# A change to a kernel

A Trainium2 kernel in raw Bass. Each change is traced through the code before it is run; then its result is given, and at the end why.

## The inputs

From the reference program:

~~~python
D_MODEL = 1024
BATCH = 1
SEQ = 1024
DEPTH = 1
DEC_BATCH = 8
DEC_SEQ = 8
PAST_LEN = 1024
PAGE_SIZE = 128
N_HEADS = 8
HEAD_DIM = 64
V_DIM = 2 * HEAD_DIM
QK_WIDTH = N_HEADS * 2 * HEAD_DIM
ATTN_WIDTH = N_HEADS * V_DIM
POOL_WINDOWS = (2, 4, 8, 16)
N_POOL_GROUPS = len(POOL_WINDOWS)
POOL_WIDTH = 1024
POOL_GROUP = POOL_WIDTH // N_POOL_GROUPS
POOL_BUF = max(POOL_WINDOWS) - 1
D_FF = 2816
CONV_W = 3
FFN_BUF = CONV_W - 1
Q_BLOCK = 128
EPS = 1e-6
NEG = -1e30
IN_WIDTH = 2 * QK_WIDTH + ATTN_WIDTH + POOL_WIDTH + 2 * D_MODEL
SPLITS = (QK_WIDTH, 2 * QK_WIDTH, 2 * QK_WIDTH + ATTN_WIDTH,
          2 * QK_WIDTH + ATTN_WIDTH + POOL_WIDTH,
          2 * QK_WIDTH + ATTN_WIDTH + POOL_WIDTH + D_MODEL)
kernel_name = "diffattn_pool_gated_hybrid_step"
~~~

The reference program's inputs, by name, type and shape:

~~~text
x_prompt: float32 [1, 1024, 1024]
x_sample: float32 [8, 8, 1024]
cache_k: float32 [1, 80, 128, 8, 128]
cache_v: float32 [1, 80, 128, 8, 128]
state_pool: float32 [1, 8, 15, 1024]
state_ffn_conv: float32 [1, 8, 2, 5632]
page_table: int32 [8, 8]
norm_mix: float32 [1, 1024]
w_in: float32 [1, 1024, 6144]
q_norm: float32 [1, 2, 64]
k_norm: float32 [1, 2, 64]
lambda_q1: float32 [1, 64]
lambda_k1: float32 [1, 64]
lambda_q2: float32 [1, 64]
lambda_k2: float32 [1, 64]
head_norm: float32 [1, 8, 128]
w_pool: float32 [1, 4, 256, 256]
pool_scale: float32 [1, 4, 256]
w_attn_branch: float32 [1, 1024, 1024]
w_pool_branch: float32 [1, 1024, 1024]
w_out: float32 [1, 1024, 1024]
norm_ffn: float32 [1, 1024]
w_up: float32 [1, 1024, 5632]
conv_w: float32 [1, 3, 5632]
conv_b: float32 [1, 5632]
w_down: float32 [1, 2816, 1024]
~~~

## The kernel

This version passes the check below. Parts that the changes do not touch are left out, as marked.

~~~python
from contextlib import ExitStack
import concourse.bass as bass
from concourse import mybir
F32 = mybir.dt.float32
F32R = mybir.dt.float32r
I32 = mybir.dt.int32
ALU = mybir.AluOpType
ACT = mybir.ActivationFunctionType
AX = mybir.AxisListType
P = 128
EPS = 1e-6
NEG = -1e30
# ... lines 13 to 19 left out
):
    D = x_prompt.shape[2]
    KT = D // P
    SEQ = x_prompt.shape[1]
    NB, NS = x_sample.shape[0], x_sample.shape[1]
    NSAMP = NB * NS
    TOK = SEQ + NSAMP
    QT = SEQ // P
    TT = QT + 1
# ... lines 29 to 35 left out
    NG, GW = w_pool.shape[1], w_pool.shape[2]
# ... lines 37 to 41 left out
    CW = 3 * P
    CHUNKS = [(0, CW), (CW, CW), (2 * CW, TOK - 2 * CW)]
# ... lines 44 to 51 left out
    def at(name, shape, dt, offset):
        n = 4
        for s in shape[1:]:
            n *= s
        assert offset >= base and offset + n <= X_END, (name, offset + n - X_END)
        return nc.alloc_sbuf_tensor_at(name, shape, dt, offset=offset)
# ... lines 58 to 97 left out
    gain_fm = const("gain_fm", [P, 16])
    act_hi = at("act_hi", [P, KT, TOK], F32R, R1)
    act_lo = at("act_lo", [P, KT, TOK], F32R, R1 + R1_BYTES // 2)
# ... lines 101 to 124 left out
    with ctx:
        PS = ctx.enter_context(nc.psum_tensor("PS", [P, 8, 512], F32))
        scores_ps = PS[:, 0:4, :].rearrange("p (c b) n -> p c (b n)", c=2)
        PJ, B_PT, B_O = 4, 6, 7
        def sem(name):
            return ctx.enter_context(nc.semaphore(name))
# ... lines 131 to 203 left out
        def pe_project(e, n, slot, s, between, first=False):
# ... lines 205 to 222 left out
        def pe_qk_transposes(e, n, slot, g, use, parts=(0, 1)):
# ... lines 224 to 323 left out
        def act_split_w(e, m, slot, piece):
# ... lines 325 to 329 left out
            e.activation(w_hi[slot][:, a:b, :, :], w_raw[:, a:b, :, :], ACT.Copy).then_inc(w_head, 1)
        def act_evac_projection(e, n, slot, s, stored):
# ... lines 332 to 334 left out
            e.activation(raw[slot][0:rows(s), s, :], PS[0:rows(s), PJ + (slot + s) % 2, 0:3 * VD],
                         ACT.Copy).then_inc(pj_free, 1)
        def act_evac_qk(e, n, slot, g, use, parts=(0, 1)):
            for part in parts:
# ... lines 339 to 341 left out
                if g < 2:
                    e.activation(dst[slot][:, 3 * g * P:3 * g * P + w], PS[:, B_O, 0:w],
                                 ACT.Copy).then_inc(b7_free, 1)
                else:
                    e.activation(dst_s[:, bass.ds(n, 1), :], PS[:, B_O, 2 * P:w].unsqueeze(1), ACT.Copy)
                    e.activation(dst[slot][:, 3 * g * P:3 * g * P + w], PS[:, B_O, 0:w],
                                 ACT.Copy).then_inc(b7_free, 1)
        def act_evac_probs(e, h, s, g):
# ... lines 350 to 352 left out
            e.activation(PTs[(PT_AT[s] + g) % 2][:, 0:w], PS[:, B_PT, 0:w], ACT.Copy).then_inc(pt_free, 1)
# ... lines 354 to 361 left out
        def act_head(e, h, slot, proj, split, stored):
            for s in range(TT):
# ... lines 364 to 393 left out
                if s >= 1:
# ... lines 395 to 398 left out
                    e.activation(osb[:, s - 1, :], PS[:, B_O, 0:VD], ACT.Copy).then_inc(b7_free, 1)
# ... lines 400 to 406 left out
        def act_phase1(e):
# ... lines 408 to 413 left out
            for t in range(TT):
                for half in range(2):
                    e.wait_ge(tr_x, 2 * t + half + 1)
                    e.activation(act_hi[:, 4 * half:4 * half + 4, t * P:t * P + rows(t)],
                                 PS[:, 2 * (t % 2) + half, :].rearrange("p (a b) -> p a b", b=P)[:, :, 0:rows(t)],
                                 ACT.Copy).then_inc(hi_x, 1)
# ... lines 420 to 437 left out
        def dve_normalize_x(e, t):
            e.wait_ge(rstd_x, t + 1)
            e.scalar_tensor_tensor(out=xt[t % 3][0:rows(t), :], in0=xt[t % 3][0:rows(t), :],
                                   scalar=rst[0:rows(t), t % 4, 0:1], in1=gain_x[0:rows(t), :],
                                   op0=ALU.mult, op1=ALU.mult).then_inc(xn_x, 1)
        def dve_tail_x(e, t):
            for half in range(2):
                e.wait_ge(hi_x, 2 * t + half + 1)
                src = PS[:, 2 * (t % 2) + half, :].rearrange("p (a b) -> p a b", b=P)[:, :, 0:rows(t)]
                e.tensor_tensor(act_lo[:, 4 * half:4 * half + 4, t * P:t * P + rows(t)], src,
                                act_hi[:, 4 * half:4 * half + 4, t * P:t * P + rows(t)].bitcast(F32),
                                ALU.subtract).then_inc(lo_x, 1)
# ... lines 450 to 455 left out
        def dve_scale_qk(e, n, slot, g):
            e.wait_ge(rstd_qk, n * 3 + g + 1)
            src = raw[slot][:, 3 * g:3 * g + 3, 0:2 * VD].rearrange("p t (c d) -> p t c d", d=HD)
            e.tensor_tensor(src, src, rs[:, 0:12].rearrange("p (t c) -> p t c", t=3).unsqueeze(3)
                            .to_broadcast([P, 3, 4, HD]), ALU.mult).then_inc(scaled_qk, 1)
        def dve_max(e, step, h, s):
# ... lines 462 to 466 left out
            e.tensor_scalar(negm[:, s % 2, :], row_max[:, s % 2, :], -SCALE, None, ALU.mult).then_inc(negm_ready, 1)
        def dve_probs(e, step, h, s):
# ... lines 469 to 474 left out
            e.scalar_tensor_tensor(out=E[b][:, 0, 0:n], in0=E[b][:, 1, 0:n], scalar=rden[:, b, 1:2],
                                   in1=E[b][:, 0, 0:n], op0=ALU.mult, op1=ALU.add).then_inc(p_ready, 1)
# ... lines 477 to 538 left out
        def pool_gain_qk(e, n, slot, g):
            e.wait_ge(scaled_qk, n * 3 + g + 1)
            part = raw[slot][:, 3 * g:3 * g + 3, 0:2 * VD]
            e.tensor_tensor(part, part, gain_qk[:, :].unsqueeze(1).to_broadcast([P, 3, 2 * VD]),
                            ALU.mult).then_inc(gained_qk, 1)
        def pool_split_w(e, m, slot, piece):
            a, b = SPLITS[piece]
            e.wait_ge(w_head, m * 3 + piece + 1)
            e.tensor_tensor(w_lo[slot][:, a:b, :, :], w_raw[:, a:b, :, :],
                            w_hi[slot][:, a:b, :, :].bitcast(F32), ALU.subtract).then_inc(w_tail, 1)
# ... lines 549 to 621 left out
        def sp_load_w(e, m):
            for x in range(3):
                e.dma_start(w_raw[:, :, x, :], w_in_v[:, :, bass.ds(m * VD + x * D, VD)]).then_inc(w_ld, 16)
        def sp_store_kv(e, h, slot):
            e.wait_ge(gained_qk, h * 3 + 3)
            for dst_p, dst_s, x in ((k_prompt, k_sample, 1), (v_prompt, v_sample, 2)):
                e.dma_start(dst_p[0, 0][:, bass.ds(h, 1), :].rearrange("(t p) a d -> p t (a d)", p=P),
                            raw[slot][:, 0:QT, x * VD:(x + 1) * VD]).then_inc(kv_st[slot], 16)
                e.dma_start(dst_s[0][:, :, bass.ds(h, 1), :].rearrange("b q a d -> (b q) (a d)"),
                            raw[slot][0:NSAMP, QT, x * VD:(x + 1) * VD]).then_inc(kv_st[slot], 16)
# ... lines 632 to 636 left out
        def sp_phase1(e):
# ... lines 638 to 661 left out
            fm_load(e, 0, gate_cols(0), lambda: e.wait_ge(w_tail, 3 * NH))
# ... lines 663 to 669 left out
        R2U = R3 + fit(KT, TOK)
        R2 = R2U + fit(KT, TOK)
# ... lines 672 to 717 left out
        N_FILL = N_FP + KT
        N_U, N_GP, N_PL, N_PB, N_AB, N_UP = N_FILL, N_FILL + KT, 3 * KT, 4 * KT, 5 * KT, 6 * KT
# ... lines 720 to 728 left out
        def pe_chunk(e, p, between):
            n, c = divmod(p, NC)
            use = NH * TT + p
            if c == 0:
                e.wait_ge(fw_tail, n + 1)
            e.wait_ge(pj_free, use + 1)
            c0, cw = CHUNKS[c]
# ... lines 736 to 742 left out
        def act_chunk(e, p):
            n, c = divmod(p, NC)
            use = NH * TT + p
            c0, cw = CHUNKS[c]
# ... lines 747 to 752 left out
            e.activation(dst, PS[:, PJ + use % 2, 0:cw], ACT.Copy).then_inc(pj_free, 1)
            if c == NC - 1 and n + 2 <= N_U:
                fm_head(e, n + 2, n % 2)
# ... lines 756 to 759 left out
        def pool_chunk(e, p):
            n, c = divmod(p, NC)
            if c == NC - 1 and n + 2 <= N_U:
                fm_tail(e, n + 2, n % 2)
                e.wait_ge(fw_tail, n + 3)
        def sp_chunk(e, p):
            n, c = divmod(p, NC)
            if c == 0 and n >= 1 and n + 2 <= N_U:
                fm_load(e, n + 2, gate_cols(n + 2) if n + 2 < N_U else w_in_cols(COL_U))
# ... lines 769 to 773 left out
        def pe_key_page(e, b, j):
            g = b * NPG + j
            e.wait_ge(k_ld[g % RK], 16 * (g // RK + 1))
            for odd in range(2):
                idx = 2 * j + odd
                e.wait_ge(kt_copied, b * KT_PER + idx - 1 if idx else b * KT_PER)
# ... lines 780 to 785 left out
        def pe_page_scores(e, b, j):
# ... lines 787 to 789 left out
            for odd in range(2):
                idx = 2 * j + odd
                e.wait_ge(kt_copied, b * KT_PER + idx + 1)
                for q in range(HG):
                    ins = e.matmul(PS[4 * NS * q:4 * NS * (q + 1), B_S + j // HALF_PG, j % HALF_PG * PAGE:(j % HALF_PG + 1) * PAGE],
                                   queries(b, 2 * q + odd), ktp[idx % 4][:, q * PAGE:(q + 1) * PAGE],
                                   start=odd == 0, stop=odd == 1)
                ins.then_inc(sc_half, 1)
        def pe_new_scores(e, b):
            for odd in range(2):
                for q in range(HG):
                    h = 2 * q + odd
                    ins = e.matmul(PS[4 * NS * q:4 * NS * (q + 1), B_NEW, 0:NSAMP], queries(b, h), kT_s[:, h, :],
# ... lines 803 to 855 left out
        def act_store(e, b, par, h):
            e.dma_start(o_dram[bass.ds(SEQ + b * NS, NS), h * VD:(h + 1) * VD],
                        os_sb[par][h // 2 * 4 * NS + h % 2 * NS:, h % 2 * VD:(h % 2 + 1) * VD][0:NS, :]).then_inc(os_st[par], 16)
        def act_key_page(e, b, j):
            for odd in range(2):
                idx = 2 * j + odd
                e.wait_ge(kt_full, b * KT_PER + idx + 1)
                if b * KT_PER + idx >= 4:
                    e.wait_ge(sc_half, b * KT_PER + idx - 3)
                e.activation(ktp[idx % 4][:, :], PS[:, B_KT + odd, :], ACT.Copy).then_inc(kt_copied, 1)
        def act_sample_exp(e, b):
            par = b % 2
            e.wait_ge(snm_ready, b + 1)
            e.activation(es[par][:, 0:PASTK], PS[:, B_S:B_S + 2, :].rearrange("p a b -> p (a b)"), ACT.Exp,
                         bias=snm[:, par, :], scale=SCALE, accum_out=sden[:, par, 0:1])
            e.activation(es[par][:, PASTK:PASTK + NSAMP], s_new[:, par, :], ACT.Exp,
                         bias=snm[:, par, :], scale=SCALE, accum_out=sden[:, par, 1:2]).then_inc(es_done, 1)
        def act_take_values(e, b):
            e.wait_ge(os_st[b % 2], b // 2 * (16 * NH) + 1)
            e.wait_ge(os_full, b + 2)
            e.activation(os_sb[b % 2][:, :], PS[:, B_OS, 0:2 * VD], ACT.Copy).then_inc(os_copied, 1)
# ... lines 877 to 897 left out
        def dve_keys(e, step, b):
            par = b % 2
            e.wait_ge(sc_new, b + 1)
            e.tensor_tensor(s_new[:, par, :], PS[:, B_NEW, 0:NSAMP], window[:, NSAMP - NS - b * NS:2 * NSAMP - NS - b * NS],
# ... lines 902 to 909 left out
            e.tensor_scalar(snm[:, par, :], smax[:, par, 2:3], -SCALE, None, ALU.mult).then_inc(snm_ready, 1)
# ... lines 911 to 913 left out
            step(e.tensor_tensor(sden[:, par, 3:4], sden[:, par, 3:4], coef[:, :], ALU.mult))
            e.tensor_scalar(pick_r[par][:, :], pick[:, 0:NH * NS], sden[:, par, 3:4], None, ALU.mult).then_inc(pick_done, 1)
# ... lines 916 to 921 left out
        def dve_phase2(e, step):
            e.wait_ge(kt_full, 1)
            step(e.memset(window[:, :], NEG))
            step(e.tensor_copy(window[:, NSAMP - NS:NSAMP], new_mask[:, :]))
            for i in range(2):
                step(e.memset(es[i][:, PASTK + NSAMP:PASTK + PAGE], 0.0))
            step(e.memset(v_new[NSAMP:P, :], 0.0))
# ... lines 929 to 960 left out
        def sp_load_page(e, g, ring, sems, cache):
            page = e.value_load(pgt[0:1, g:g + 1], min_val=0, max_val=NPHYS - 1)
            e.dma_start(ring[g % len(ring)][:, :], cache[0, bass.ds(page, 1)].rearrange("a p h d -> (a p) (h d)")
# ... lines 964 to 972 left out
        def sp_load_new_values(e):
            e.dma_start(v_new[0:NSAMP, :], v_sample[0].rearrange("b q h d -> (b q) (h d)")).then_inc(vn_ld, 16)
        def after_first(j):
            return not (isinstance(j, int) and j == 0)
# ... lines 977 to 999 left out
                if step in CHUNK_AT:
                    sp_chunk(e, CHUNK_AT[step])
        r = Region(STREAM, RING)
        fw_raw = r("fw_raw", [P, KT, P])
        fw_hi, fw_lo, fw_at = [], [], []
        for i in range(2):
            fw_at.append(r.at)
# ... lines 1007 to 1013 stand in the diff
        sig_p = at("sig_p", [P, KT, TOK], F32, R3)
        UE = BUF + SEQ + NB * (BUF + NS)
        r = Region(R2U, R2)
        u_ext = [r(f"u_ext{i}", [P, UE]) for i in range(2)]
        u_sum = [r(f"u_sum{i}", [P, UE]) for i in range(2)]
        u_col = [r(f"u_col{i}", [P, NSAMP + BUF]) for i in range(2)]
        sp_rows = r("sp_rows", [NB * BUF, D])
        u_rows = r("u_rows", [NSAMP + BUF, D])
        gain_rows = at("gain_rows", [2 * KT, P], F32, RING + 2 * fit(D))
        r = Region(RING + fit(D), RING + 2 * fit(D))
        conv_rows = [r(f"conv_rows{i}", [4 * FT, P]) for i in range(2)]
        ffn_rows = r("ffn_rows", [P, 6, P])
# ... lines 1026 to 1031 stand in the diff
        st_col = [r(f"st_col{i}", [P, 4, 2 + 2 * NB]) for i in range(2)]
        fw_ld = sem("fw_ld")
        fw_head = sem("fw_head")
        fw_tail = sem("fw_tail")
        fm_full = sem("fm_full")
        fm_free = sem("fm_free")
        prep_ld = sem("prep_ld")
        sp_ld = sem("sp_ld")
# ... lines 1040 to 1043 left out
        pre_copied = sem("pre_copied")
        u_ready = sem("u_ready")
        d_done = sem("d_done")
        ucol_ready = sem("ucol_ready")
        ur_full = sem("ur_full")
        ur_copied = sem("ur_copied")
        ur_st = sem("ur_st")
        gp_done = sem("gp_done")
# ... lines 1052 to 1058 stand in the diff
        scaled_o = sem("scaled_o")
        o_tr = sem("o_tr")
        ot_done = sem("ot_done")
        o_head = sem("o_head")
        o_tail = sem("o_tail")
        sa_ld = [sem(f"sa_ld{i}") for i in range(2)]
        sa_done = sem("sa_done")
        m_sum = sem("m_sum")
# ... lines 1067 to 1072 left out
        def fm_done(e, n):
            e.wait_ge(fm_full, n + 3)
        def fm_parts(slot):
            b = 3 * slot
            return ((PS[:, b:b + 2, 0:CW], 0, 2 * CW), (PS[:, b + 2:b + 3, 0:TOK - 2 * CW], 2 * CW, TOK))
        def cols(tile, lo, hi):
            v = tile[:, lo:hi]
# ... lines 1080 to 1117 stand in the diff
                for kt in range(KT):
                    for w, x, first, last in ((fw_hi, hi, True, False), (fw_hi, lo, False, False), (fw_lo, hi, False, True)):
                        ins = e.matmul(PS[:, 3 * slot + c, 0:cw], w[slot][:, kt, :], x[:, kt, c0:c0 + cw],
                                       start=first and kt == 0, stop=last and kt == KT - 1)
            ins.then_inc(fm_full, 1)
        def pairs(e, n0, body):
            with e.Fori(0, KT // 2) as i:
                for slot in range(2):
                    body(n0 + i * 2 + slot, i * 2 + slot, slot)
        def o_index(idx):
            return QT if idx == 0 else idx - 1
        def pe_o_transposes(e, idx, n_rows):
            e.wait_ge(scaled_o, idx + 1)
            for half in range(2):
                e.wait_ge(ot_done, idx * 2)
                for j in range(4):
                    h = 4 * half + j
                    ins = e.transpose(PS[:, 6 + half, j * P:j * P + n_rows], o_tile[0:n_rows, h * P:(h + 1) * P],
                                      ident[0:n_rows, 0:n_rows])
                ins.then_inc(o_tr, 1)
        def pe_phase3(e):
# ... lines 1139 to 1150 left out
            def u_rows_transpose(m):
# ... lines 1152 to 1154 left out
                e.transpose(PS[0:NSAMP + BUF, 7, 0:P], u_col[m % 2][:, :], ident[:, :]).then_inc(ur_full, 1)
# ... lines 1156 to 1160 left out
            for m in range(KT):
                pe_fm_tile(e, N_U + m, m % 2, act_hi, act_lo)
# ... lines 1163 to 1166 left out
                else:
                    u_rows_transpose(m - 1)
                if m + 1 < KT:
                    prefix_transpose(m + 1)
            pe_fm_tile(e, N_GP, 0, act_hi, act_lo)
            u_rows_transpose(KT - 1)
            pe_fm_tile(e, N_GP + 1, 1, act_hi, act_lo)
# ... lines 1174 to 1189 stand in the diff
        def act_phase3(e):
            phase2_over(e)
            e.wait_ge(prep_full, 1)
            for m in range(KT):
                n = N_U + m
                fm_head(e, n + 1, 1 - m % 2)
                if m == 0:
# ... lines 1197 to 1202 left out
                samples = ext[:, BUF + SEQ:UE].rearrange("p (b x) -> p b x", b=NB)
                e.wait_ge(pre_full, m + 1)
                e.activation(samples[:, :, 0:BUF], PS[:, 6, 0:NB * BUF].rearrange("p (b x) -> p b x", b=NB),
                             ACT.Copy).then_inc(pre_copied, 1)
                fm_done(e, n)
                b = 3 * (m % 2)
                e.activation(ext[:, BUF:BUF + 2 * CW].rearrange("p (a b) -> p a b", a=2), PS[:, b:b + 2, 0:CW], ACT.Copy)
                e.activation(ext[:, BUF + 2 * CW:BUF + SEQ], PS[:, b + 2, 0:SEQ - 2 * CW], ACT.Copy).then_inc(u_ready, 1)
                e.activation(samples[:, :, BUF:BUF + NS],
                             PS[:, b + 2, SEQ - 2 * CW:TOK - 2 * CW].rearrange("p (b x) -> p b x", b=NB),
                             ACT.Copy).then_inc(fm_free, 1)
                if m:
                    act_u_rows(e, m - 1)
                if m < N_FP:
                    e.activation(sig_p[:, m, :], sig_p[:, m, :], ACT.Sigmoid)
            def gate(n, m, slot):
                fm_done(e, n)
                for ps, lo, hi in fm_parts(slot):
                    ins = e.activation(cols(sig_p[:, m, :], lo, hi), ps, ACT.Sigmoid)
                ins.then_inc(fm_free, 1)
# ... lines 1223 to 1257 stand in the diff
                e.wait_ge(m_sum, m + 1)
                e.activation(flat(m_hi, m), sa_ring[slot][:, :], ACT.Copy).then_inc(m_head, 1)
            def act_sig_a(pair, slot):
                e.wait_ge(sa_ld[slot], pair * 16 + 16)
                e.activation(sa_ring[slot][:, :], sa_ring[slot][:, :], ACT.Sigmoid).then_inc(sa_done, 1)
            act_sig_a(0, 0)
            with e.Fori(0, KT // 2 - 1) as i:
                for slot in range(2):
                    merged_head(N_AB + i * 2 + slot, i * 2 + slot, slot, i)
            merged_head(N_UP - 2, KT - 2, 0, KT // 2 - 1)
            fm_head(e, N_UP, 0)
            fm_done(e, N_UP - 1)
# ... lines 1270 to 1272 left out
            e.activation(m_hi[:, KT - 1, :], sa_ring[1][:, :], ACT.Copy).then_inc(m_head, 1)
        def act_u_rows(e, m):
            e.wait_ge(ur_full, m + 1)
            e.activation(u_rows[:, m * P:(m + 1) * P], PS[0:NSAMP + BUF, 7, 0:P], ACT.Copy).then_inc(ur_copied, 1)
        def dve_pool_tile(e, step, m):
            e.wait_ge(u_ready, m + 1)
            e.wait_ge(fm_free, N_U + m + 3)
# ... lines 1280 to 1287 left out
            e.scalar_tensor_tensor(out=dT[:, m, 0:SEQ], in0=s[:, BUF:BUF + SEQ], scalar=1.0 / win,
                                   in1=ext[:, BUF:BUF + SEQ], op0=ALU.mult, op1=ALU.subtract)
            v = s[:, BUF + SEQ:UE].rearrange("p (b x) -> p b x", b=NB)
            x = ext[:, BUF + SEQ:UE].rearrange("p (b x) -> p b x", b=NB)
            step(e.scalar_tensor_tensor(out=dT[:, m, SEQ:TOK].rearrange("p (b x) -> p b x", b=NB),
                                        in0=v[:, :, BUF:BUF + NS], scalar=1.0 / win, in1=x[:, :, BUF:BUF + NS],
                                        op0=ALU.mult, op1=ALU.subtract))
            w = win - 1
            step(e.tensor_tensor(dT[:, m, 0:w], s[:, BUF:BUF + w], inv_cnt[:, 0:w], ALU.mult))
# ... lines 1297 to 1302 stand in the diff
                            ALU.add).then_inc(sumsq_o, 1)
            e.wait_ge(rstd_o, idx + 1)
            v = o.rearrange("p (h d) -> p h d", h=NH)
            e.tensor_tensor(v, v, rst[0:n_rows, 0, 0:NH].unsqueeze(2).to_broadcast([n_rows, NH, VD]), ALU.mult).then_inc(scaled_o, 1)
        def dve_take_o(e, idx, n_rows, c0):
            e.wait_ge(o_tr, idx * 2 + 2)
# ... lines 1309 to 1315 stand in the diff
            e.tensor_copy(gain_fm[:, KT:2 * KT], PS[:, 7, KT:2 * KT])
            e.tensor_copy(conv_c[:, :, :].rearrange("p a b -> p (a b)"), PS[:, 7, 2 * KT:PREP7])
            pre = ffn_pre[:, :, :, :].rearrange("p a b c -> p (a b c)")
            e.tensor_copy(pre[:, 0:4 * P], PS[:, 6, :])
            e.tensor_copy(pre[:, 4 * P:4 * P + 3 * P // 2], PS[:, 7, PREP7:PREP7 + 3 * P // 2]).then_inc(prep_done, 1)
            for i in range(2):
                e.wait_ge(ga_st[i], 16 * KT // 2)
# ... lines 1323 to 1340 stand in the diff
                step.n = n0 + i * 2
                for slot in range(2):
                    m = i * 2 + slot
                    dve_normalize_o(e, step, m + 1)
                    fm_done(e, N_PB + m)
                    for ps, lo, hi in fm_parts(slot):
                        v = cols(flat(sig_p, m), lo, hi)
                        ins = e.tensor_tensor(v, ps, v, ALU.mult)
# ... lines 1349 to 1359 stand in the diff
                e.wait_ge(sa_done, m + 1)
                for ps, lo, hi in fm_parts(slot):
                    v = cols(sa, lo, hi)
                    ins = e.tensor_tensor(v, ps, v, ALU.mult)
                ins.then_inc(fm_free, 1)
                between(0)
                e.wait_ge(fm_free, N_AB + m + 3)
# ... lines 1367 to 1369 left out
                e.tensor_tensor(flat(m_lo, m), sa[:, :], flat(m_hi, m).bitcast(F32),
                                ALU.subtract).then_inc(m_tail, 1)
# ... lines 1372 to 1376 left out
        def dve_d_tail(e, kt):
            e.wait_ge(d_head, kt + 1)
            e.tensor_tensor(act_lo[:, kt, :], dT[:, kt, :], act_hi[:, kt, :].bitcast(F32),
                            ALU.subtract).then_inc(d_tail, 1)
        def pool_phase3(e, step):
# ... lines 1382 to 1387 left out
            for m in range(KT):
                fm_tail(e, N_U + m + 1, 1 - m % 2)
                e.wait_ge(u_ready, m + 1)
                e.wait_ge(fm_free, N_U + m + 3)
                if m >= 2:
                    e.wait_ge(ur_full, m - 1)
                x = u_ext[m % 2]
                e.tensor_copy(u_col[m % 2][:, 0:NSAMP].rearrange("p (b q) -> p b q", b=NB),
                              x[:, BUF + SEQ:UE].rearrange("p (b x) -> p b x", b=NB)[:, :, BUF:BUF + NS]
                              ).then_inc(ucol_ready, 1)
# ... lines 1398 to 1405 stand in the diff
                step.n = n0 + i * 4
                for slot in range(2):
                    m = i * 2 + slot
                    pool_rstd_o(e, step, m + 1)
                    fm_tail(e, N_PB + m + 1, 1 - slot)
            step.n = n0 + 2 * KT
            pairs(e, N_AB, lambda n, m, slot: fm_tail(e, n + 1, 1 - slot))
        def pool_rstd_o(e, step, idx):
            e.wait_ge(sumsq_o, idx + 1)
# ... lines 1415 to 1417 left out
        UR_STORES = 1 + NB + 1
        def w_in_cols(c):
            return w_in_v[:, :, bass.ds(c, P)]
        def matrix_cols(w):
            v = w[0].rearrange("(kt p) n -> p kt n", p=P)
            return lambda c: v[:, :, bass.ds(c, P)]
# ... lines 1424 to 1441 left out
        def sp_phase3(e):
            phase2_over(e)
            e.dma_start(sp_rows[:, :], state_pool[0].rearrange("b r n -> (b r) n")).then_inc(sp_ld, 16)
            e.dma_start(o_tile[0:NSAMP, :], o_dram[SEQ:TOK, :]).then_inc(o_ld, 16)
            e.dma_start(pool_sample[0, :, 0:BUF - NS, :], state_pool[0, :, NS:BUF, :]).then_inc(ur_st, 16)
            for m in range(1, KT):
                fm_load(e, N_U + m, w_in_cols(COL_U + m * P))
            for i in range(2):
                fm_load(e, N_GP + i, w_in_cols(COL_GP + (N_FP + i) * P))
            e.wait_ge(ur_copied, KT)
# ... lines 1452 to 1459 stand in the diff
                e.dma_start(o_tile[:, :], o_dram[bass.ds(i * P, P), :]).then_inc(o_ld, 16)
                fm_load(e, N_PB + 1 + i, matrix_cols(w_pool_branch)(P + i * P))
# ... lines 1462 to 1473 stand in the diff
                e.wait_ge(m_tail, i + 1)
                e.dma_start(sa_ring[slot][:, :].unsqueeze(1), ga_dram[:, bass.ds(i + 2, 1), :]).then_inc(sa_ld[slot], 16)
            with e.Fori(0, KT // 2 - 1) as k:
                for slot in range(2):
                    fm_load(e, N_AB + 2 + k * 2 + slot, matrix_cols(w_attn_branch)(2 * P + (k * 2 + slot) * P))
                    load_behind_merge(k * 2 + slot, slot)
            fm_load(e, N_UP, matrix_cols(w_up)(0))
# ... lines 1481 to 1484 left out
        wo_raw = at("wo_raw", [P, KT, D], F32, R3)
        x1 = at("x1", [P, TT, D], F32, R2U - fit(TT, D))
        wo_hi = at("wo_hi", [P, KT, D], F32R, R1)
        wo_lo = at("wo_lo", [P, KT, D], F32R, R1 + fit(KT, D))
        gain_h = at("gain_h", [P, D], F32, R1 + 2 * fit(KT, D))
        xn = at("xn", [P, D], F32, RING)
# ... lines 1491 to 1504 left out
        def pe_phase4(e):
            for t in range(TT):
                if t < 2:
                    e.wait_ge(fm_free, N_UP + 1 + t)
                if t >= 2:
                    e.wait_ge(x1_done, t - 1)
                for kt in range(KT):
# ... lines 1512 to 1516 left out
                    for a, w, first, last in ((m_h, wo_hi, True, False), (m_h, wo_lo, False, False), (m_l, wo_hi, False, True)):
                        for half in range(2):
                            ins = e.matmul(PS[0:rows(t), 2 * (t % 2) + half, :], a, w[:, kt, half * 512:(half + 1) * 512],
                                           start=first and kt == 0, stop=last and kt == KT - 1)
# ... lines 1521 to 1533 left out
        def h_half(t, half):
            ps = PS[:, 6 + half, :].rearrange("p (a b) -> p a b", b=P)[:, :, 0:rows(t)]
            s = (slice(None), slice(4 * half, 4 * half + 4), slice(t * P, t * P + rows(t)))
            return ps, m_hi[s], m_lo[s]
        def act_wo_head(e, kt):
# ... lines 1539 to 1541 left out
            e.activation(wo_hi[:, kt, :], wo_raw[:, kt, :], ACT.Copy).then_inc(wo_head, 1)
        def dve_wo_tail(e, kt):
            e.wait_ge(wo_head, kt + 1)
            e.tensor_tensor(wo_lo[:, kt, :], wo_raw[:, kt, :], wo_hi[:, kt, :].bitcast(F32),
                            ALU.subtract).then_inc(wo_tail, 1)
        def act_phase4(e):
            for kt in range(2, KT):
                act_wo_head(e, kt)
            for t in range(TT + 1):
# ... lines 1551 to 1556 left out
                if t:
                    for half in range(2):
                        e.wait_ge(tr_h, 2 * (t - 1) + half + 1)
                        ps, hi, _ = h_half(t - 1, half)
                        e.activation(hi, ps, ACT.Copy).then_inc(hi_h, 1)
        def dve_phase4(e, step):
# ... lines 1563 to 1566 left out
            for t in range(TT):
                e.wait_ge(wo_full, t + 1)
                if t == QT:
                    e.memset(x1[NSAMP:P, t, :], 0.0)
# ... lines 1571 to 1575 left out
                e.scalar_tensor_tensor(out=xn[0:rows(t), :], in0=x1[0:rows(t), t, :], scalar=rst[0:rows(t), t % 4, 0:1],
                                       in1=gain_h[0:rows(t), :], op0=ALU.mult, op1=ALU.mult).then_inc(xn_h, 1)
            dve_h_tail(e, TT - 1)
        def dve_h_tail(e, t):
            for half in range(2):
                e.wait_ge(hi_h, 2 * t + half + 1)
                ps, hi, lo = h_half(t, half)
                e.tensor_tensor(lo, ps, hi.bitcast(F32), ALU.subtract).then_inc(lo_h, 1)
# ... lines 1584 to 1596 left out
        FE = 2 + SEQ + NB * (2 + NS)
        FC = FE - 2
        r = Region(R1, X0)
        f_hi = [r(f"f_hi{i}", [P, TOK + NSAMP], F32R) for i in range(4)]
        f_lo = [r(f"f_lo{i}", [P, SEQ], F32R) for i in range(4)]
# ... lines 1602 to 1605 left out
        r = Region(RING, R2U - fit(TT, D))
# ... lines 1607 to 1627 left out
        def each_unit(e, body, last):
# ... lines 1629 to 1634 left out
            last(UNITS, 1)
        def samples(tile, rows_):
            return tile[:, 2 + SEQ:FE].rearrange("p (b x) -> p b x", b=NB)[:, :, rows_]
# ... lines 1638 to 1640 left out
        def down_uses(j):
            tiles = [("tile", *down_tile(u)) for u in range(2 * TT)]
            states = [("states", None, None)]
            return tiles[:4] + states + tiles[4:] if isinstance(j, int) and j == UNITS - 1 else tiles + states
        wd_last = [(fw_hi[k][:, :, :].rearrange("p a b -> p (a b)"), fw_lo[k][:, :, :].rearrange("p a b -> p (a b)"))
                   for k in range(2)]
        def down_weights(j, k):
            return wd_last[k] if isinstance(j, int) and j == UNITS - 1 else (wd_hi[k][:, :], wd_lo[k][:, :])
        def pe_down(e, j, par):
            e.wait_ge(st_copied, 4 * j + 4)
            waited = False
            for u, (what, t, half) in enumerate(down_uses(j)):
# ... lines 1653 to 1658 left out
                else:
# ... lines 1660 to 1663 left out
                    for k in range(2):
                        f_h = f_hi[2 * par + k][:, t * P:(t + 1) * P]
                        w_h, w_l = down_weights(j, k)
                        terms = ((f_h, w_h, True, False), (f_h, w_l, False, t == QT))
                        if t < QT:
                            terms += ((f_lo[2 * par + k][:, t * P:(t + 1) * P], w_h, False, True),)
                        for a, w, first, last in terms:
                            ins = e.matmul(PS[:, bank, :], a, w[:, half * 512:(half + 1) * 512],
                                           start=first and k == 0, stop=last and k == 1)
                ins.then_inc(dn_full, 1)
        def pe_phase5(e):
            def before_chunk(c):
# ... lines 1676 to 1678 left out
                elif c == 1:
# ... lines 1680 to 1682 left out
            def unit(j, par, end):
                for q in range(4):
                    if q == 0 and not after_first(j):
                        pe_fm_tile_by_chunk(e, N_UP, 0, m_hi, m_lo, before_chunk)
                    else:
                        pe_fm_tile(e, N_UP + 4 * j + q, q % 2, m_hi, m_lo)
# ... lines 1689 to 1691 left out
        def act_f_head(e, j, par, k):
            e.wait_ge(prod_ready, 2 * j + k + 1)
            i = 2 * par + k
            e.activation(f_hi[i][:, 0:SEQ], f_c[1][:, 0:SEQ], ACT.Copy)
            e.activation(f_hi[i][:, SEQ:TOK].rearrange("p (b x) -> p b x", b=NB), samples(f_c[1], slice(0, NS)),
                         ACT.Copy).then_inc(f_head, 1)
        def act_phase5(e):
            e.wait_ge(f_zeros, 1)
            def unit(j, par, end):
                for q in range(4):
                    x = 4 * j + q
                    n = N_UP + x
                    if q < 3 or not end:
                        fm_head(e, n + 1, (q + 1) % 2)
# ... lines 1706 to 1712 left out
                    if q >= 2 and not end:
# ... lines 1714 to 1716 left out
                        e.activation(wd_hi[k][:, :], wd_raw[:, :], ACT.Copy).then_inc(wd_head, 1)
                    if after_first(j) or q >= 2:
                        e.wait_ge(conv_done, x - 1)
                    fm_done(e, n)
                    ext, b = f_ext[q % 2], 3 * (q % 2)
                    e.activation(ext[:, 2:2 + 2 * CW].rearrange("p (a b) -> p a b", a=2), PS[:, b:b + 2, 0:CW], ACT.Copy)
                    e.activation(ext[:, 2 + 2 * CW:2 + SEQ], PS[:, b + 2, 0:SEQ - 2 * CW], ACT.Copy)
                    e.activation(samples(ext, slice(2, 2 + NS)),
                                 PS[:, b + 2, SEQ - 2 * CW:TOK - 2 * CW].rearrange("p (b x) -> p b x", b=NB),
                                 ACT.Copy).then_inc(fm_free, 1)
                    a = (q % 2) * FT + 2 * j + q // 2
                    pre = ffn_pre[:, :, :, :].rearrange("p a b c -> p (a b) c")[:, bass.ds(a, 1), :]
                    e.activation(samples(ext, slice(0, 2)), pre.rearrange("p a (b r) -> p (a b) r", b=NB),
                                 ACT.Copy).then_inc(ext_ready, 1)
                    if end and q == 3:
                        act_wd_last(e, j, 0)
            def act_wd_last(e, j, k):
                e.wait_ge(wd_ld, (2 * j + k) * 16 + 16)
                fm_done(e, N_UP + 4 * j + 2 + k)
                e.activation(wd_last[k][0], wd_raw[:, :], ACT.Copy).then_inc(wd_head, 1)
            def last(j, par):
# ... lines 1738 to 1742 left out
            e.activation(y_part[0:NSAMP, :], x1[NSAMP:P, QT, :], ACT.Copy).then_inc(y_upper, 1)
# ... lines 1744 to 1759 left out
        def dve_product(e, j, par, k, between=lambda: None):
            e.wait_ge(silu_done, 2 * j + k + 1)
            e.wait_ge(conv_done, 4 * j + 2 * k + 2)
            e.tensor_tensor(f_c[1][:, 0:FC], f_c[1][:, 0:FC], f_c[0][:, 0:FC], ALU.mult).then_inc(prod_ready, 1)
# ... lines 1764 to 1767 left out
            e.tensor_tensor(f_hi[i][:, TOK:TOK + NSAMP].rearrange("p (b x) -> p b x", b=NB), samples(f_c[1], slice(0, NS)),
                            f_hi[i][:, SEQ:TOK].bitcast(F32).rearrange("p (b x) -> p b x", b=NB),
                            ALU.subtract).then_inc(f_tail, 1)
        def dve_down(e, j, par, first=0, end=None):
            for u, (what, t, half) in list(enumerate(down_uses(j)))[first:end]:
# ... lines 1773 to 1782 left out
                if u == 7 and isinstance(j, int) and j == UNITS - 1:
                    e.wait_ge(y_upper, 1)
                    e.tensor_tensor(x1[0:NSAMP, QT, :], x1[0:NSAMP, QT, :], y_part[0:NSAMP, :], ALU.add).then_inc(y_added, 1)
# ... lines 1786 to 1807 left out
        def pool_phase5(e, step):
# ... lines 1809 to 1811 left out
            def unit(j, par, end):
                for q in range(4):
# ... lines 1814 to 1816 left out
                    if q >= 2:
                        e.wait_ge(wd_head, 2 * j + q - 1)
                        w_h, w_l = wd_last[q - 2] if end else (wd_hi[q - 2][:, :], wd_lo[q - 2][:, :])
                        e.tensor_tensor(w_l, wd_raw[:, :], w_h.bitcast(F32), ALU.subtract).then_inc(wd_tail, 1)
            each_unit(e, unit, lambda j, par: None)
        w_up_cols = matrix_cols(w_up)
        def sp_wait_states(e, j):
            e.wait_ge(dn_free, j * DOWN_USES + (7 if isinstance(j, int) and j == UNITS - 1 else 2 + DOWN_USES))
# ... lines 1825 to 1830 left out
        def sp_load_down(e, kt):
            if after_first(kt):
                e.wait_ge(wd_tail, kt)
            e.dma_start(wd_raw[:, :], w_down[0, bass.ds(kt * P, P), :]).then_inc(wd_ld, 16)
# ... lines 1835 to 1929 left out
~~~

## The check

Each version is built for the chip and then run in the instruction-level simulator with its race detector on. The run must end, and the outputs must be finite and agree with the reference within bounds. A version can fail by a data race, a semaphore race, a deadlock, NaN or inf, wrong values, a read of memory that it has not written, or a refusal by the build. The simulator fills memory that was never written with NaN and refuses most reads of bytes that still belong to an earlier tile.

## Change 1, to the kernel above

~~~diff
--- before.py
+++ after.py
@@ -1007,7 +1007,8 @@
             fw_hi.append(r(f"fw_hi{i}", [P, KT, P], F32R))
             fw_lo.append(r(f"fw_lo{i}", [P, KT, P], F32R))
         dT = at("dT", [P, KT, TOK], F32, R2)
-        oT = at("oT", [P, KT, TOK], F32, R2)
+        po_hi = at("po_hi", [P, KT, TOK], F32R, R2)
+        po_lo = at("po_lo", [P, KT, TOK], F32R, R2U)
         m_hi = at("m_hi", [P, KT, TOK], F32R, R2)
         sa_ring = [at(f"sa_ring{i}", [P, TOK], F32, RING + i * fit(TOK)) for i in range(2)]
         m_lo = at("m_lo", [P, KT, TOK], F32R, R2U)
@@ -1026,6 +1027,7 @@
         r = Region(RING, R3)
         o_tile = r("o_tile", [P, D])
         o_sq = r("o_sq", [P, D])
+        o_tmp = o_sq[:, :].rearrange("p (h t) -> p h t", h=KT)
         r = Region(late_at, R1)
         conv_c = r("conv_c", [P, 4, 2 * FT])
         ffn_pre = r("ffn_pre", [P, 6, 8, NB * 2])
@@ -1052,7 +1054,6 @@
         d_head = sem("d_head")
         d_tail = sem("d_tail")
         po_head = sem("po_head")
-        po_tail = sem("po_tail")
         o_ld = sem("o_ld")
         sumsq_o = sem("sumsq_o")
         rstd_o = sem("rstd_o")
@@ -1080,38 +1081,56 @@
             return v.rearrange("p (a b) -> p a b", a=2 if lo == 0 else 1)
         def flat(tile, m):
             return tile[:, bass.ds(m, 1), :].rearrange("p a t -> p (a t)")
+        POOL_LOADS = 2
+        def weights(n):
+            return n if isinstance(n, int) and n < N_PB else n - (KT - POOL_LOADS)
         def fm_load(e, n, src, also_wait=None):
             if not (isinstance(n, int) and n == 0):
-                e.wait_ge(fw_tail, n)
+                e.wait_ge(fw_tail, weights(n))
             if also_wait is not None:
                 also_wait()
             e.dma_start(fw_raw[:, 0:src.shape[1], :], src).then_inc(fw_ld, 16)
         def fm_head(e, n, slot, kts=KT):
-            e.wait_ge(fw_ld, n * 16 + 16)
+            e.wait_ge(fw_ld, weights(n) * 16 + 16)
             if isinstance(n, int) and n < N_FILL + 2:
                 if n >= 2:
                     e.wait_ge(pj_full, NH * TT + NC * (n - 1))
+            elif isinstance(n, int) and n == N_PB:
+                fm_done(e, N_PL + KT // 2 - 1)
             else:
                 fm_done(e, n - 2)
             e.activation(fw_hi[slot][:, 0:kts, :], fw_raw[:, 0:kts, :], ACT.Copy).then_inc(fw_head, 1)
         def fm_tail(e, n, slot, kts=KT):
-            e.wait_ge(fw_head, n + 1)
+            e.wait_ge(fw_head, weights(n) + 1)
             e.tensor_tensor(fw_lo[slot][:, 0:kts, :], fw_raw[:, 0:kts, :],
                             fw_hi[slot][:, 0:kts, :].bitcast(F32), ALU.subtract).then_inc(fw_tail, 1)
-        def pe_fm_tile(e, n, slot, hi, lo, k0=0, kts=KT, ready=None):
-            e.wait_ge(fw_tail, n + 1)
+        def pe_fm_tile(e, n, slot, hi, lo, ready=None):
+            e.wait_ge(fw_tail, weights(n) + 1)
             e.wait_ge(fm_free, n + 1)
-            for kt in range(kts):
+            for kt in range(KT):
                 if ready is not None:
-                    e.wait_ge(ready, k0 + kt + 1)
+                    ready(kt)
                 for w, x, first, last in ((fw_hi, hi, True, False), (fw_hi, lo, False, False), (fw_lo, hi, False, True)):
                     for c, (c0, cw) in enumerate(CHUNKS):
-                        ins = e.matmul(PS[:, 3 * slot + c, 0:cw], w[slot][:, kt, :],
-                                       x[:, k0 + kt, c0:c0 + cw],
-                                       start=first and kt == 0, stop=last and kt == kts - 1)
+                        ins = e.matmul(PS[:, 3 * slot + c, 0:cw], w[slot][:, kt, :], x[:, kt, c0:c0 + cw],
+                                       start=first and kt == 0, stop=last and kt == KT - 1)
+            ins.then_inc(fm_full, 1)
+        def pe_pool_map(e, m):
+            g, load = m // 2, m // (KT // POOL_LOADS)
+            n, slot = N_PL + m, m % 2
+            e.wait_ge(fw_tail, N_PL + load + 1)
+            e.wait_ge(fm_free, n + 1)
+            w_h, w_l = [t[load][:, :, :].rearrange("p (k a) b -> p k (a b)", a=2) for t in (fw_hi, fw_lo)]
+            for k in range(2):
+                kt = 2 * g + k
+                e.wait_ge(d_tail, kt + 1)
+                for w, x, first, last in ((w_h, act_hi, True, False), (w_h, act_lo, False, False), (w_l, act_hi, False, True)):
+                    for c, (c0, cw) in enumerate(CHUNKS):
+                        ins = e.matmul(PS[:, 3 * slot + c, 0:cw], w[:, g % 2 * 2 + k, slot * P:(slot + 1) * P],
+                                       x[:, kt, c0:c0 + cw], start=first and k == 0, stop=last and k == 1)
             ins.then_inc(fm_full, 1)
         def pe_fm_tile_by_chunk(e, n, slot, hi, lo, before_chunk):
-            e.wait_ge(fw_tail, n + 1)
+            e.wait_ge(fw_tail, weights(n) + 1)
             e.wait_ge(fm_free, n + 1)
             for c, (c0, cw) in enumerate(CHUNKS):
                 before_chunk(c)
@@ -1174,16 +1193,17 @@
             e.wait_ge(ur_copied, KT)
             pe_o_transposes(e, 0, NSAMP)
             for m in range(KT):
-                pe_fm_tile(e, N_PL + m, m % 2, act_hi, act_lo, k0=m // 2 * 2, kts=2, ready=d_tail)
+                pe_pool_map(e, m)
             for m in range(2):
-                pe_fm_tile(e, N_PB + m, m, act_hi, act_lo, ready=po_tail)
+                pe_fm_tile(e, N_PB + m, m, po_hi, po_lo,
+                           ready=(lambda kt: e.wait_ge(fm_free, N_PL + kt + 3)) if m == 0 else None)
                 pe_o_transposes(e, m + 1, P)
             with e.Fori(0, KT // 2 - 1) as i:
                 for slot in range(2):
-                    pe_fm_tile(e, N_PB + 2 + i * 2 + slot, slot, act_hi, act_lo)
+                    pe_fm_tile(e, N_PB + 2 + i * 2 + slot, slot, po_hi, po_lo)
                     pe_o_transposes(e, i * 2 + slot + 3, P)
-            for m in range(2):
-                pe_fm_tile(e, N_AB + m, m, act_hi, act_lo, ready=o_tail)
+            pe_fm_tile_by_chunk(e, N_AB, 0, act_hi, act_lo, lambda c: e.wait_ge(o_tail, min(3 * c + 4, TT)))
+            pe_fm_tile(e, N_AB + 1, 1, act_hi, act_lo)
             with e.Fori(0, KT // 2 - 1) as i:
                 for slot in range(2):
                     pe_fm_tile(e, N_AB + 2 + i * 2 + slot, slot, act_hi, act_lo)
@@ -1223,35 +1243,31 @@
             fm_head(e, N_GP + 1, 1)
             gate(N_GP, KT - 2, 0)
             act_u_rows(e, KT - 1)
-            fm_head(e, N_PL, 0, 2)
+            fm_head(e, N_PL, 0)
             gate(N_GP + 1, KT - 1, 1)
             e.wait_ge(d_done, KT)
-            for kt in range(4):
-                e.activation(act_hi[:, kt, :], dT[:, kt, :], ACT.Copy).then_inc(d_head, 1)
-            for g in range(NG):
-                n = N_PL + 2 * g
-                fm_head(e, n + 1, 1, 2)
-                if g < NG - 2:
-                    for kt in (2 * g + 4, 2 * g + 5):
-                        e.activation(act_hi[:, kt, :], dT[:, kt, :], ACT.Copy).then_inc(d_head, 1)
-                for k in range(2):
-                    m = 2 * g + k
-                    fm_done(e, n + k)
-                    for ps, lo, hi in fm_parts(k):
-                        ins = e.activation(cols(dT[:, m, :], lo, hi), ps, ACT.Copy,
-                                           scale=gain_fm[:, KT + m:KT + m + 1])
-                    ins.then_inc(fm_free, 1)
-                    if k == 0:
-                        fm_head(e, n + 2, 0, 2 if g < NG - 1 else KT)
-                for k in range(2):
-                    m = 2 * g + k
-                    e.wait_ge(fm_free, n + k + 3)
-                    e.activation(act_hi[:, m, :], dT[:, m, :], ACT.Copy).then_inc(po_head, 1)
-            pairs(e, N_PB, lambda n, m, slot: fm_head(e, n + 1, 1 - slot))
-            e.wait_ge(ot_done, 2 * TT)
-            fm_done(e, N_AB - 1)
-            for kt in range(KT):
-                e.activation(act_hi[:, kt, :], oT[:, kt, :], ACT.Copy).then_inc(o_head, 1)
+            def d_parts(kts):
+                for kt in kts:
+                    e.activation(act_hi[:, kt, :], dT[:, kt, :], ACT.Copy).then_inc(d_head, 1)
+            d_parts(range(5))
+            for m in range(KT):
+                fm_done(e, N_PL + m)
+                for ps, lo, hi in fm_parts(m % 2):
+                    ins = e.activation(cols(po_hi[:, m, :], lo, hi), ps, ACT.Copy, scale=gain_fm[:, KT + m:KT + m + 1])
+                ins.then_inc(po_head, 1)
+                d_parts(range(m + 5, min(m + 6, KT)))
+                if m == 0:
+                    fm_head(e, N_PL + 1, 1)
+                if m == KT // 2:
+                    fm_head(e, N_PB, 0)
+            def o_part(idx, n_rows, c0):
+                e.wait_ge(ot_done, idx * 2 + 2)
+                e.activation(act_hi[:, :, bass.ds(c0, n_rows)], o_tmp[:, :, 0:n_rows], ACT.Copy).then_inc(o_head, 1)
+            def o_behind(n, m, slot):
+                fm_head(e, n + 1, 1 - slot)
+                o_part(m + 1, P, m * P)
+            o_part(0, NSAMP, SEQ)
+            pairs(e, N_PB, o_behind)
             def merged_head(n, m, slot, pair):
                 fm_head(e, n + 1, 1 - slot)
                 act_sig_a(pair + slot, 1 - slot)
@@ -1297,6 +1313,8 @@
             e.tensor_tensor(dT[:, m, 0:w], dT[:, m, 0:w], ext[:, BUF:BUF + w], ALU.subtract).then_inc(d_done, 1)
         def dve_normalize_o(e, step, idx, n_rows=P):
             e.wait_ge(o_ld, idx * 16 + 16)
+            if not (isinstance(idx, int) and idx == 0):
+                e.wait_ge(o_tail, idx)
             o, s = o_tile[0:n_rows, :], sst[0:n_rows, 0, 0:NH]
             step(e.tensor_tensor(o_sq[0:n_rows, :], o, o, ALU.mult))
             e.tensor_reduce(s, o_sq[0:n_rows, :].rearrange("p (h d) -> p h d", h=NH), AX.X,
@@ -1309,7 +1327,10 @@
             for half in range(2):
                 ps = PS[:, 6 + half, :].rearrange("p (a b) -> p a b", a=4)[:, :, 0:n_rows]
                 g = gain_fm[:, 4 * half:4 * half + 4].unsqueeze(2).to_broadcast([P, 4, n_rows])
-                e.tensor_tensor(oT[:, 4 * half:4 * half + 4, bass.ds(c0, n_rows)], ps, g, ALU.mult).then_inc(ot_done, 1)
+                e.tensor_tensor(o_tmp[:, 4 * half:4 * half + 4, 0:n_rows], ps, g, ALU.mult).then_inc(ot_done, 1)
+            e.wait_ge(o_head, idx + 1)
+            e.tensor_tensor(act_lo[:, :, bass.ds(c0, n_rows)], o_tmp[:, :, 0:n_rows],
+                            act_hi[:, :, bass.ds(c0, n_rows)].bitcast(F32), ALU.subtract).then_inc(o_tail, 1)
         def dve_phase3(e, step):
             e.wait_ge(prep_full, 1)
             e.tensor_scalar(gain_fm[:, 0:KT], PS[:, 7, 0:KT], 1.0 - LAMBDA_INIT, None, ALU.mult)
@@ -1323,18 +1344,19 @@
             for m in range(KT):
                 dve_pool_tile(e, step, m)
             dve_normalize_o(e, step, 0, NSAMP)
-            for kt in range(4):
+            e.wait_ge(ur_st, UR_STORES * 16)
+            for kt in range(5):
                 dve_d_tail(e, kt)
-            for g in range(NG):
-                if g < NG - 2:
-                    dve_d_tail(e, 2 * g + 4)
-                    dve_d_tail(e, 2 * g + 5)
-                for k in range(2):
-                    m = 2 * g + k
-                    e.wait_ge(po_head, m + 1)
-                    e.tensor_tensor(act_lo[:, m, :], dT[:, m, :], act_hi[:, m, :].bitcast(F32),
-                                    ALU.subtract).then_inc(po_tail, 1)
-            e.wait_ge(po_tail, KT)
+            for m in range(KT):
+                e.wait_ge(po_head, m + 1)
+                for ps, lo, hi in fm_parts(m % 2):
+                    ins = e.scalar_tensor_tensor(out=cols(po_lo[:, m, :], lo, hi), in0=ps,
+                                                 scalar=gain_fm[:, KT + m:KT + m + 1],
+                                                 in1=cols(po_hi[:, m, :].bitcast(F32), lo, hi),
+                                                 op0=ALU.mult, op1=ALU.subtract)
+                ins.then_inc(fm_free, 1)
+                if m + 5 < KT:
+                    dve_d_tail(e, m + 5)
             dve_take_o(e, 0, NSAMP, SEQ)
             n0 = step.n
             with e.Fori(0, KT // 2) as i:
@@ -1349,11 +1371,6 @@
                     ins.then_inc(fm_free, 1)
                     dve_take_o(e, m + 1, P, m * P)
             step.n = n0 + KT
-            for kt in range(KT):
-                e.wait_ge(o_head, kt + 1)
-                e.tensor_tensor(act_lo[:, kt, :], oT[:, kt, :], act_hi[:, kt, :].bitcast(F32),
-                                ALU.subtract).then_inc(o_tail, 1)
-            e.wait_ge(ur_st, UR_STORES * 16)
             def merge(m, slot, between=lambda kt: None):
                 sa = sa_ring[slot]
                 fm_done(e, N_AB + m)
@@ -1398,8 +1415,8 @@
                 e.tensor_copy(u_col[m % 2][:, NSAMP:NSAMP + BUF], x[:, SEQ:SEQ + BUF]).then_inc(ucol_ready, 1)
             fm_tail(e, N_GP + 1, 1)
             pool_rstd_o(e, step, 0)
-            for m in range(KT):
-                fm_tail(e, N_PL + m, m % 2, 2)
+            for k in range(POOL_LOADS):
+                fm_tail(e, N_PL + k, k)
             fm_tail(e, N_PB, 0)
             n0 = step.n
             with e.Fori(0, KT // 2) as i:
@@ -1452,8 +1469,10 @@
             e.dma_start(pool_prompt[0, 0], u_rows[NSAMP:NSAMP + BUF, :]).then_inc(ur_st, 16)
             for b in range(NB):
                 e.dma_start(pool_sample[0, b, BUF - NS:BUF, :], u_rows[b * NS:(b + 1) * NS, :]).then_inc(ur_st, 16)
-            for m in range(KT):
-                fm_load(e, N_PL + m, w_pool[0, m // 2].rearrange("(kt p) n -> p kt n", p=P)[:, :, m % 2 * P:(m % 2 + 1) * P])
+            for k in range(POOL_LOADS):
+                e.wait_ge(fw_tail, N_PL + k)
+                e.dma_start(fw_raw[:, :, :].rearrange("p (k a) b -> p k (a b)", a=2),
+                            w_pool[0, 2 * k:2 * k + 2].rearrange("g (kt p) n -> p (g kt) n", p=P)).then_inc(fw_ld, 16)
             fm_load(e, N_PB, matrix_cols(w_pool_branch)(0))
             with e.Fori(0, KT - 1) as i:
                 e.wait_ge(o_tr, i * 2 + 2)
@@ -1462,12 +1481,12 @@
             e.wait_ge(o_tr, 2 * TT - 2)
             e.dma_start(o_tile[:, :], o_dram[SEQ - P:SEQ, :]).then_inc(o_ld, 16)
             fm_load(e, N_AB, matrix_cols(w_attn_branch)(0))
+            fm_load(e, N_AB + 1, matrix_cols(w_attn_branch)(P))
             for i in range(2):
                 e.wait_ge(ga_st[i], 16 * KT // 2)
-            e.wait_ge(o_tr, 2 * TT)
+            e.wait_ge(o_tail, TT)
             for m in range(2):
                 e.dma_start(sa_ring[m][:, :], ga_dram[:, m, :]).then_inc(sa_ld[m], 16)
-            fm_load(e, N_AB + 1, matrix_cols(w_attn_branch)(P))
             def load_behind_merge(i, slot):
                 e.wait_ge(m_sum, i + 1)
                 e.dma_start(wo_raw[:, bass.ds(i, 1), :], w_out[0, bass.ds(i * P, P), :].unsqueeze(1)).then_inc(wo_ld, 16)
~~~

### Trace

1. The hunks in order.
 - Buffers: `oT` goes. `po_hi` at R2 (aliases `dT`, `m_hi`), `po_lo` at R2U (aliases `m_lo`, `u_ext`, `u_sum`, `u_col`, `sp_rows`, `u_rows`). `o_tmp` is a view of `o_sq`.
 - Semaphore `po_tail` goes.
 - `weights(n)` renumbers `fw_ld`, `fw_head`, `fw_tail` after N_PB. `pe_pool_map` is new.
 - PE: pool maps, `po_hi`/`po_lo` operands, by-chunk N_AB.
 - ACT: `d_parts`, po heads out of PSUM, `o_part`.
 - DVE: `o_tail` wait in normalize, `o_tmp`, `act_lo` columns, po tails.
 - Pool: two tails. SP: two pool loads, the N_AB+1 load moved, `o_tail` wait before the `sa_ring` loads.

2. Weight counts. KT=8, POOL_LOADS=2, so weights(N_PB)=N_PL+8-6=N_PL+2. The pool loads are numbers N_PL and N_PL+1. `fm_load(N_PB)` waits `fw_tail` N_PL+2, after both. N_AB becomes N_PL+10. Phase 5 uses the same helpers with n ≥ N_UP, so it shifts too. For symbolic n at or past N_PB the subtraction applies; symbolic n below N_PB would be wrong. Phase 2 `act_chunk` calls `fm_head(e, n + 2, ...)` with n from `divmod(p, NC)` and compares `n + 2 <= N_U` in Python, so p is an integer. The counts agree.

3. `fm_head(N_PL)` on slot 0: integer n, not below N_FILL+2 (N_PL=24, N_FILL=N_FP+8; N_U=N_FILL, N_GP=N_FILL+8, and the gates number KT-N_FP=2, so N_FP=6, N_FILL=14, N_GP=22). It waits `fm_done(22)`, the last reader of slot 0. `fm_head(N_PL+1)` at m=0 waits `fm_done(23)`, the last reader of slot 1. Good.
 `fm_head(N_PB)` at m=4 into slot 0 waits fm_done(N_PL+3). Load 0 serves m=0..3 (`m // 4`), so its readers are finished. `fm_head(N_PB+1)` into slot 1 waits fm_done(N_PB-1), which is m=7. The Pool tails: `fm_tail(N_PL)` writes `fw_lo[0]` after `fw_head`, itself behind fm_done(22). Good.

4. Weight layout. `fw_raw` [P,8,128] viewed `p (k a) b -> p k (a b)` with a=2 is [P,4,256]. The source `g (kt p) n -> p (g kt) n` for two groups is index g*2+kt, 256 columns. PE reads `g % 2 * 2 + k`, columns slot*128. For m=5: g=2, load=1, index 0+k, columns 128:256. That matches w_pool[2]. Does the grouping `(g kt)` after a split form one legal step? The g stride is 256·256 and the kt stride is 128·256, and 2·128·256=256·256, so they merge.

5. Does PE start each pool map with the bank free? `fm_free` n+1: fm_free began ahead by 2, by `fm_done` at n+3 style counts. For N_PL+m, fm_free ≥ N_PL+m+1 means the tile m-2 was released, now by DVE after the po tail. Formerly ACT incremented. The handoff ACT→DVE: N_GP+1's gate is ACT's increment (value N_PL+2), and DVE's first pool increment follows `po_head` 1, an ACT increment after that gate. Ordered. N_PB increments are DVE's as before. The next ACT increment of `fm_free` appears in phase 5, behind fm_done for later tiles. Ordered.

6. `po_hi[:, m]` over `dT[:, m]`. ACT writes po_hi[m] while dT[m] must have been read by ACT (d_head m) and DVE (`dve_d_tail(m)`). ACT waits fm_done(N_PL+m), and PE's map m waited `d_tail` ≥ kt+1 with kt = 2(m//2)+1. For m=0: d_tail 2. For m=7: d_tail 8. So both readers of dT[m] are done. DVE tail m+5 reads dT[m+5], overwritten only at po_hi m+5, behind the same wait. The byte rows coincide at equal fit.

7. Deadlock over the lookahead of 5. ACT d_parts 0..4, then m=0 waits map 0, which needs d_tail 2: DVE gives tails 0..4 after `e.wait_ge(ur_st, UR_STORES*16)`. Those stores need `ur_copied` KT on SP; PE and ACT finish u_rows before. SP issues the stores before the pool loads. No loop. ACT m=0 then emits d_head 6; DVE after po_head 1 frees map 2 and does tail 5. Map 4 needs d_tail 6, map 6 needs d_tail 8: DVE's tail 7 comes at m=2. Fine. `fm_head(N_PL+1)` at m=0 needs load N_PL+1, after `fw_tail` N_PL+1, which Pool gives. `fm_head(N_PB)` at m=4 needs the N_PB load, after fw_tail N_PL+2. Pool does both. Fine.

8. `po_lo` at R2U over `u_ext`, `u_sum`, `u_rows`, `sp_rows`. Is every reader done before DVE's first write? DVE itself waited `ur_st`, covering u_rows' DMA readers; those stores imply ur_copied KT, hence u_col's PE reads. DVE's own pool tiles precede in order, and d_done was waited by ACT, whose po_head DVE waits. sp_rows readers are PE's prefix transposes, before the maps. The `ur_st` also counts the pool_sample copy: 1+NB+1 stores in total, equal to UR_STORES. Pool's reads of u_ext end with ucol_ready, read by PE before ur_full. Closed.

9. PSUM: ACT and DVE both read fm_parts of one tile. ACT's po_head is on the last of two activations, and the queue completes in order; DVE waits it. While DVE reads tile m, ACT handles tile m+1 in the other three banks. PE writes m+2 after fm_free. Clean. The stt takes one PSUM tensor and one SBUF tensor plus a [P,1] scalar. `cols(po_hi[:, m, :].bitcast(F32), lo, hi)` receives a 2-D view; `cols` does `tile[:, lo:hi]` and a rearrange. Legal. ACT's rounded product and DVE's gain·ps subtract give the tail.

10. PE's reads of `po_hi`/`po_lo` for N_PB. `ready(kt)` waits fm_free N_PL+kt+3, DVE's increment after po_lo[kt]. For kt=7: N_PL+10 = N_PB+2. At N_PB, `fm_free` ≥ N_PB+1 is met by m=6's increment. N_PB+1 needs N_PB+2, m=7. No cycle, since DVE emits all eight without PE's N_PB tile.

11. The o path. `o_part(0)` on ACT writes act_hi[:, :, SEQ:TOK] after ot_done 2. Are the readers of act_hi, the pool maps, done? ACT passed fm_done(N_PL+7), so yes; N_PB tiles now read po. DVE's act_lo write waits o_head, also behind that. ot_done: two per index; PE waits `ot_done` idx*2 before transposes into banks 6 and 7. Good.
 `o_tmp` aliases `o_sq`. Sequence on DVE: `dve_normalize_o(0)` uses o_sq, then take_o(0) writes o_tmp, waits o_head 1, writes act_lo, o_tail 1. `dve_normalize_o(1)` waits o_tail 1 before rewriting o_sq, so the same-engine write-after-read and ACT's read are both covered. In take_o, was o_sq's reader finished? tensor_reduce gives sumsq_o; rstd_o waited; o_tr follows. DVE reads o_tmp after its own ot_done write, with ACT's wait on ot_done 2idx+2 preceding o_head. Ordered.

12. Loop order for pair i, slot: DVE normalize(m+1) → fm part of N_PB+m → take_o(m+1). ACT fm_head(N_PB+m+1) waits fm_done(N_PB+m-1), then o_part(m+1). PE: N_PB+m, transposes(m+1), needing scaled_o m+2, given by normalize(m+1), which needs o_tail m+1 from take_o(m). take_o(m) needs o_head m+1 = o_part(m) in ACT's previous trip. ACT's fm_head(m+1) load: SP's `fm_load(N_PB+1+i)` follows `o_tr` 2i+2 and the o_tile load; fw_tail by Pool. o_tr 2i+2 is transposes(i), before. Fine. At m=7: fm_head(N_AB) needs the load after `o_tr` 2TT-2=16, transposes(7). Fine.

13. N_AB: fw_hi slot 0. By chunk: CW=384, chunk 0 = tokens 0..383 = blocks 0,1,2 = idx 1,2,3, needs o_tail 4: min(4,9). Chunk 1: 7. Chunk 2 includes tiles 6,7 and samples: min(10,9)=9. Right. `o_tail` reaches TT=9 there.
 SP moves `fm_load(N_AB+1)` before the ga_st and sa loads: it waits fw_tail weights(N_AB+1), which is Pool's N_AB tail, in the last trip of Pool's N_PB loop. Fine. `fm_head(N_AB+1)` waits fm_done(N_AB-1).
 `sa_ring` at RING covers fw? It aliases o_tile/o_sq; the wait `o_tail` TT covers o_tmp's readers, ACT included through o_head.

14. m_hi over po_hi: merged_head writes m_hi[0] after m_sum 1, which follows DVE's fm_done(N_AB), past N_PB+7 on PE. m_lo over po_lo likewise. wo_raw at R3 over sig_p is unchanged in its waits. `m_hi[m]` over dead `dT` is fine.

15. The step counter: `step.n = n0 + KT` after the DVE loop; take_o and the new wait use no step. The o_tail wait for symbolic idx is at m+1, an ordinary expression as before with `o_ld`. Removed `po_tail`/`o_head` loops: any left-out use of o_head, o_tail counts of KT in later phases cannot be seen. `act_lo` in later phases: `wo_hi` over R1 is written by act_wo_head behind its own waits, left out; PE still reads act through N_AB.

16. Self-ordering on DVE: `dve_take_o`'s `ot_done` pair, then DVE reading o_tmp after `o_head`: covered through ACT. po_lo then PE via fm_free on the last of two ops; FIFO completion on DVE covers the first. `ffn`/conv rows at RING+fit(D) alias o_sq but were consumed at prep_full. 

17. Weighing: no count, alias or order fails. The riskiest access is `po_lo` over the live u rows, closed by the DVE wait on `ur_st`, and `po_hi` over `dT`, closed by PE's `d_tail` wait behind fm_done. Left-out lines and the strided operands are the residual risk. The forecast is that the version passes.

Verdict before the run: it passes the check (chance of passing: 77 in 100).

### Result

The version passed the check. It also gave the right result on a Trainium2 chip.

## Why change 1 passed

A near version failed with a data race:

~~~text
RaceCondition: Single-core race (core 0)
WRITE(o_sq_157) without proper synchronization with prior op WRITE(sa_ring0_140) that updates sa_ld0 to 16, but this WRITE only waited on sa_ld0 >= 0. The prior op is SDMA packets on HWDGE queue of SP (qSPDynamicHW) engines 0,1,2,3,4,5,6,7,8,9,10,11,12,13,14,15 (#282 on engine 0).
Prior Instruction I-2357 :  SP DMACopy wait:S[o_tr]>=18 out=[dt.float32@sa_ring0_140_set:[[1088, 128], [1, 1088]]] in=[dt.float32@ga_scratch_set:[[8704, 128], [1, 1088]]] queue=qSPDynamicHW mode=Copy oob_is_err=True cce_op=AluOpType.bypass single_packet=False ant_dge_precooked=True  update:S[sa_ld0]+=16
[cut]
~~~

From that version to this one:

~~~diff
--- before.py
+++ after.py
@@ -1482,10 +1482,10 @@
             e.dma_start(o_tile[:, :], o_dram[SEQ - P:SEQ, :]).then_inc(o_ld, 16)
             fm_load(e, N_AB, matrix_cols(w_attn_branch)(0))
+            fm_load(e, N_AB + 1, matrix_cols(w_attn_branch)(P))
             for i in range(2):
                 e.wait_ge(ga_st[i], 16 * KT // 2)
-            e.wait_ge(o_tr, 2 * TT)
+            e.wait_ge(o_tail, TT)
             for m in range(2):
                 e.dma_start(sa_ring[m][:, :], ga_dram[:, m, :]).then_inc(sa_ld[m], 16)
-            fm_load(e, N_AB + 1, matrix_cols(w_attn_branch)(P))
             def load_behind_merge(i, slot):
                 e.wait_ge(m_sum, i + 1)
~~~

The change gives `o_sq` a second life: `dve_take_o` now writes `o_tmp`, a view of it, after `o_tr`, and ACT then reads it in `o_part`. `sa_ring[0]` starts at RING and has 1088 floats a partition, 4352 bytes. `o_tile` takes the first 4096 bytes, so `sa_ring[0]` reaches 256 bytes into `o_sq`, and `sa_ring[1]` lies over the rest of it.

The load is safe because SP waits `e.wait_ge(o_tail, TT)`. The ninth `o_tail` increment follows DVE's last read of `o_tmp`, and DVE waited `o_head` idx+1 before it, so ACT's read is over too.

The near version waited `e.wait_ge(o_tr, 2 * TT)`, which is 18, and the message prints `wait:S[o_tr]>=18` on the SP copy into `sa_ring0`. That count says that PE finished the transposes; it does not cover the `dve_take_o` that follows the last of them. DVE's write to `o_sq` waited on `sa_ld0 >= 0`, so nothing ordered the two. It is an `o_tmp` write of the last `dve_take_o`, since every other printed write to `o_sq` comes before the last transposes. Before the change 18 was enough: `o_sq` was last read before `sumsq_o`, ahead of the transposes, and `dve_take_o` wrote `oT`.

The deciding rule, that overlapping accesses of an engine and an SP DMA need a wait when one of them writes, comes from the message and the code. The move of `fm_load(e, N_AB + 1, ...)` only takes it out from behind the later wait; it is not needed for order.

The trace in hindsight. The forecast was right. Step 13 decided it: `o_tail` at TT covers the readers of `o_tmp`, "ACT included through o_head". It gave no byte overlap. Step 17 ranked `po_lo` and `po_hi` as the riskiest accesses, while the near version broke at `sa_ring`.

Step 15's "PE still reads act through N_AB" is false: PE reads `act_hi` and `act_lo` in all eight tiles, N_AB to N_AB+7. Its doubt about later uses of `o_head` and `o_tail` rested on left-out lines, as did step 16's "consumed at prep_full" and the waits of `act_wo_head`. The pass settles these for the simulator, and the right result on the chip supports them. The recounted values for `fw_tail`, `fm_free`, `d_tail` and the chunk waits 4, 7 and 9 hold.

To carry over. When a change gives a scratch buffer a later use, find every tile placed over its bytes by adding offsets. Check that the wait before each overwrite counts the new last reader and not the old one.
